# A change to a kernel

A Trainium2 kernel in raw Bass. Each change is traced through the code before it is run; then its result is given, and at the end why.

## The inputs

From the reference program:

~~~python
D_MODEL = 1024
BATCH = 1
SEQ = 1024
DEPTH = 1
SSM_WIDTH = D_MODEL // 2
SSM_GROUP = 16
SSM_GROUPS = SSM_WIDTH // SSM_GROUP
SSM_STATE = 64
N_HEADS = 8
HEAD_DIM = 64
ATTN_WIDTH = N_HEADS * HEAD_DIM
KV_DIM = HEAD_DIM
IDX_HEADS = 4
IDX_DIM = 64
INDEX_TOPK = 256
Q_BLOCK = 128
N_BRANCH = 2
D_FF = -(-8 * D_MODEL // (3 * 256)) * 256
RMS_EPS = 1e-6
DT_MIN = 1e-3
DT_MAX = 1e-1
IN_SIZES = (SSM_WIDTH, ATTN_WIDTH, KV_DIM, KV_DIM, IDX_HEADS * IDX_DIM, IDX_DIM, IDX_HEADS, N_BRANCH * D_MODEL)
IN_COLS = sum(IN_SIZES)
IN_SPLITS = tuple(int(s) for s in np.cumsum(IN_SIZES)[:-1])
DEPTH_2 = 2
SSD_HEAD_DIM = 64
SSD_WIDTH = D_MODEL
SSD_HEADS = SSD_WIDTH // SSD_HEAD_DIM
SSD_GROUPS = 4
SSD_STATE = 128
SSD_CONV = 4
SSD_CHUNK = 128
SSD_CONV_CH = SSD_WIDTH + 2 * SSD_GROUPS * SSD_STATE
DA_QK_DIM = 64
DA_V_DIM = 128
DA_HEADS = D_MODEL // DA_V_DIM
DA_QK_WIDTH = DA_HEADS * 2 * DA_QK_DIM
DA_WIDTH = DA_HEADS * DA_V_DIM
REL_BUCKETS = 32
REL_MAX_DIST = 128
def setup_inputs(seed=0):
    out = dict(first_inputs(seed))
    for name, value in second_inputs(seed + 1).items():
        if name != "x":
            out[name + "_2"] = value
    return out
def setup_inputs(seed=0):
    import zlib
    import numpy as np
    out = dict(_drawn_inputs(seed))
    spreads = {}
    factors = {'norm1_g': 3.127,
     'A_re': 8.0,
     'B_re': 3.105,
     'B_im': 3.172,
     'C_re': 3.15,
     'C_im': 3.205,
     'b_glu': 8.0,
     'q_norm_g': 8.0,
     'k_norm_g': 8.0,
     'idx_k_norm_g': 6.019}
    for name, (base, spread) in spreads.items():
        noise = np.random.default_rng([zlib.crc32(name.encode()), seed]).standard_normal(out[name].shape)
        drawn = base * np.exp(spread * noise) if base else spread * noise
        out[name] = __import__('jax').numpy.asarray(drawn.astype(out[name].dtype))
    for name, factor in factors.items():
        out[name] = (out[name] * factor).astype(out[name].dtype)
    return out
~~~

## The kernel

This version passes the check below. Parts that the changes do not touch are left out, as marked.

~~~python
from contextlib import ExitStack
import numpy as np
import concourse.bass as bass
from concourse import mybir
from concourse.alu_op_type import AluOpType as ALU
F32 = mybir.dt.float32
F32R = mybir.dt.float32r
U32 = mybir.dt.uint32
ACT = mybir.ActivationFunctionType
AX = mybir.AxisListType
P = 128
L = 1024
D = 1024
TT = L // P
KD = D // P
NC = 512
EPS = 1e-6
DMA = 16
HUGE = 1e30
class Place:
# ... lines 21 to 38 left out
            def _(pool):
                for first, end in runs:
                    pool.sem_clear(range(first, end))
# ... lines 42 to 45 left out
    def sem(self, name):
        sem = self.ctx.enter_context(self.nc.semaphore(f"{self.tag}_{name}"))
        self.numbers.append(sem.num)
        return sem
    def store_sem(self, name):
        return self.nc.alloc_semaphore(f"{self.tag}_{name}")
class Link:
    def __init__(self, eng, sem):
        self.eng, self.sem, self.base, self.n = eng, sem, 0, 0
# ... lines 55 to 77 left out
def pairs(eng, n, body):
# ... lines 79 to 93 left out
            def _(pool):
                pool.memset(ident[:, :], 0.0).then_inc(zero, 1)
                pool.wait_ge(zero, 1)
                pool.affine_select(out=ident[:, :], in_=ident[:, :], compare_op=ALU.not_equal, fill=1.0,
                                   base=0, pattern=[[-1, P]], channel_multiplier=1).then_inc(made, 1)
                pool.wait_ge(made, 1)
def norm_to_features(nc, tag, x, g, XT, ident):
    with Place(nc, tag) as pl:
# ... lines 102 to 108 left out
        ld = [pl.sem(f"x_loaded{t}") for t in range(TT)]
# ... lines 110 to 119 left out
        with nc.Block() as block:
            @block.sync
            def _(sp):
                for t in range(TT):
                    sp.dma_start(xin[:, t, :], x[t * P:(t + 1) * P, :]).then_inc(ld[t], DMA)
                    if t == 1:
                        sp.dma_start(gc[:, :], g.rearrange("(k p) -> p k", p=P),
                                     allow_slow_non_contiguous=True).then_inc(g_ld, DMA)
            @block.scalar
            def _(act):
                act.sem_inc(summed, 2)
                for t in range(TT):
                    act.wait_ge(ld[t], DMA)
# ... lines 133 to 136 left out
                def body(t, s, r):
                    act.wait_ge(gained, t + 3)
                    act.activation(XT[:, 0, :, bass.ds(t * P, P)], xg[:, s, :, :], ACT.Copy).then_inc(hi, 1)
                pairs(act, TT, body)
            @block.vector
            def _(dve):
# ... lines 143 to 157 left out
                def body(t, s, r):
                    if s == 0:
                        diagonal(t, 0)
                        diagonal(t + 1, 1)
                    gain(t, s)
                pairs(dve, TT, body)
            @block.gpsimd
            def _(pool):
                pool.sem_inc(stored, 2)
                def body(t, s, r):
                    pool.wait_ge(hi, t + 1)
                    pool.tensor_tensor(XT[:, 1, :, bass.ds(t * P, P)], xg[:, s, :, :],
                                       XT[:, 0, :, bass.ds(t * P, P)].bitcast(F32), ALU.subtract).then_inc(stored, 1)
                pairs(pool, TT, body)
# ... lines 172 to 182 left out
def project(nc, tag, XT, segments):
    G, B = 8, 4
    with Place(nc, tag) as pl:
# ... lines 186 to 192 left out
        out_st = pl.store_sem("out_stored")
        staged = pl.sem("stage_free")
        summed = pl.sem("group_summed")
        moved = pl.sem("group_moved")
        def each(eng, work):
            done = 0
            for seg in segments:
# ... lines 200 to 202 left out
                pairs(eng, chunks, lambda c, s, r: work(c + done, s, r + done // 2, c * width, width, seg))
                done += chunks
        with nc.Block() as block:
            @block.sync
            def _(sp):
                def body(c, s, r, col, width, seg):
                    sp.wait_ge(split, c + 1)
                    sp.dma_start(w[:, s, :, :width],
                                 seg[0].rearrange("(k p) n -> p k n", p=P)[:, :, bass.ds(col, width)]).then_inc(w_ld[s], DMA)
                each(sp, body)
# ... lines 213 to 215 left out
                def body(c, s, r, col, width, seg):
                    dve.wait_ge(w_ld[s], (r + 1) * DMA)
                    dve.wait_ge(summed, G * c + G)
                    dve.tensor_copy(ws[:, s, 0, :, :width], w[:, s, :, :width]).then_inc(rounded, 1)
                    dve.wait_ge(rounded, c + 1)
                    dve.tensor_tensor(ws[:, s, 1, :, :width], w[:, s, :, :width], ws[:, s, 0, :, :width].bitcast(F32),
                                      ALU.subtract).then_inc(split, 1)
                each(dve, body)
            @block.tensor
            def _(pe):
                pe.sem_inc(summed, 2 * G)
                def body(c, s, r, col, width, seg):
                    pe.wait_ge(split, c + 3)
                    for g in range(G):
                        pe.wait_ge(moved, c * G + g + 1)
# ... lines 231 to 240 left out
            def _(act):
                act.sem_inc(moved, B)
                def body(c, s, r, col, width, seg):
                    n = NC if seg[2] else width
                    for g in range(G):
                        act.wait_ge(summed, c * G + g + 1 + 2 * G)
                        act.wait_ge(staged, c * G + g + 1)
                        act.activation(stage[:, g % B, :n], acc[:, g % B, :n], seg[3]).then_inc(moved, 1)
                each(act, body)
            @block.gpsimd
            def _(pool):
                pool.sem_inc(staged, B)
                def body(c, s, r, col, width, seg):
                    n = NC if seg[2] else width
                    for g in range(G):
# ... lines 256 to 259 left out
                        pool.wait_ge(moved, c * G + g + 1 + B)
                        pool.dma_start(dst, stage[:, g % B, :n]).then_inc(out_st, DMA)
                        pool.wait_ge(out_st, (c * G + g + 1) * DMA)
                        pool.sem_inc(staged, 1)
                each(pool, body)
def reduce_tokens(nc, tag, AT, W, res, out):
# ... lines 266 to 270 left out
    with Place(nc, tag) as pl:
# ... lines 272 to 277 left out
        ld = [pl.sem(f"item_loaded{s}") for s in range(2)]
        res_ld = pl.store_sem("residual_loaded")
# ... lines 280 to 284 left out
        out_st = pl.store_sem("out_stored")
        def items(eng, h, body):
            def call(k, turn, j):
                i = h * KP + (k if turn is None else 1 + j)
                s = i % 2
                if turn is None:
# ... lines 291 to 300 left out
        with nc.Block() as block:
            @block.sync
            def _(sp):
                for h in range(2):
                    def body(k, i, s, before, first, last):
                        sp.wait_ge(split, i + 1)
                        sp.dma_start(a[:, s, :, :], Av[bass.ds(k, 1)].rearrange("i p k t -> (i p) k t")).then_inc(ld[s], DMA)
                        sp.dma_start(w[:, s, :, :], Wv[bass.ds(k, 1), :, :, h * NC:(h + 1) * NC].rearrange(
                            "i p k n -> (i p) k n")).then_inc(ld[s], DMA)
                    items(sp, h, body)
# ... lines 311 to 330 left out
            def _(act):
                for h in range(2):
                    def body(k, i, s, before, first, last):
                        act.wait_ge(ld[s], (before + 1) * 2 * DMA)
                        act.wait_ge(used, i + 1)
                        act.activation(sa[:, s, 0, :, :], a[:, s, :, :], ACT.Copy)
                        act.activation(sw[:, s, 0, :, :], w[:, s, :, :], ACT.Copy).then_inc(rounded, 1)
                    items(act, h, body)
# ... lines 339 to 341 left out
                def body(k, i, s, before, first, last):
                    dve.wait_ge(rounded, i + 1)
                    dve.tensor_tensor(sa[:, s, 1, :, :], a[:, s, :, :], sa[:, s, 0, :, :].bitcast(F32), ALU.subtract)
                    dve.tensor_tensor(sw[:, s, 1, :, :], w[:, s, :, :], sw[:, s, 0, :, :].bitcast(F32),
                                      ALU.subtract).then_inc(split, 1)
# ... lines 347 to 355 left out
            def _(pool):
                pool.dma_start(y[:, :, :], res.rearrange("(t p) n -> p t n", p=P)).then_inc(res_ld, DMA)
                for h in range(2):
                    for t in range(TT):
                        pool.wait_ge(added, h * TT + t + 1)
                        pool.dma_start(out[t * P:(t + 1) * P, h * NC:(h + 1) * NC],
                                       y[:, t, h * NC:(h + 1) * NC]).then_inc(out_st, DMA)
                pool.wait_ge(out_st, 2 * TT * DMA)
def swiglu_up(nc, tag, XT, Wg, Wu, hT):
    F = Wg.shape[1]
    CW = 2 * P
    chunks, G = F // CW, 4
    Wgv = Wg.rearrange("(k p) n -> p k n", p=P)
    Wuv = Wu.rearrange("(k p) n -> p k n", p=P)
    with Place(nc, tag) as pl:
# ... lines 371 to 381 left out
        gated = pl.sem("group_gated")
        out_st = pl.sem("out_stored")
        h_free = pl.sem("h_free")
        with nc.Block() as block:
            @block.sync
            def _(sp):
                def body(c, s, r):
                    sp.wait_ge(split, c + 1)
                    sp.dma_start(w[:, s, 0, :, :], Wgv[:, :, bass.ds(c * CW, CW)]).then_inc(w_ld[s], DMA)
                    sp.dma_start(w[:, s, 1, :, :], Wuv[:, :, bass.ds(c * CW, CW)]).then_inc(w_ld[s], DMA)
                pairs(sp, chunks, body)
            @block.tensor
            def _(pe):
                pe.sem_inc(summed, 2 * G)
                def body(c, s, r):
                    pe.wait_ge(split, c + 3)
                    for g in range(G):
                        m, half = g // 2, g % 2
                        pe.wait_ge(gated, c * G + g + 1)
# ... lines 401 to 404 left out
                pairs(pe, chunks, body)
            @block.scalar
            def _(act):
                act.sem_inc(h_free, 2)
                def body(c, s, r):
                    for g in range(G):
                        act.wait_ge(summed, c * G + g + 1 + 2 * G)
                        act.wait_ge(gated, c * G + g + 1)
                        act.activation(sil[:, g % 2, :], acc[:, g % 2, 0, :], ACT.Silu).then_inc(silu_done, 1)
                        act.wait_ge(gated, c * G + g + 3)
                        act.dma_start(hT[bass.ds(c * CW + (g // 2) * P, P), (g % 2) * NC:(g % 2 + 1) * NC],
                                      h[:, g % 2, :]).then_inc(out_st, DMA)
                        act.wait_ge(out_st, (c * G + g + 1) * DMA)
                        act.sem_inc(h_free, 1)
                pairs(act, chunks, body)
            @block.vector
            def _(dve):
                dve.sem_inc(gated, 2)
                def body(c, s, r):
                    for g in range(G):
                        dve.wait_ge(silu_done, c * G + g + 1)
                        dve.wait_ge(h_free, c * G + g + 1)
                        dve.tensor_tensor(h[:, g % 2, :], acc[:, g % 2, 1, :], sil[:, g % 2, :],
                                          ALU.mult).then_inc(gated, 1)
                pairs(dve, chunks, body)
            @block.gpsimd
            def _(pool):
                pool.sem_inc(split, 2)
                def body(c, s, r):
                    pool.wait_ge(w_ld[s], (r + 1) * 2 * DMA)
                    pool.wait_ge(summed, G * c + G)
                    pool.sem_inc(passed, 1)
                    pool.tensor_copy(ws[:, s, 0], w[:, s]).then_inc(rounded, 1)
                    pool.wait_ge(rounded, c + 1)
                    pool.tensor_tensor(ws[:, s, 1], w[:, s], ws[:, s, 0].bitcast(F32), ALU.subtract).then_inc(split, 1)
                pairs(pool, chunks, body)
def merge_branches(nc, tag, ysT, yaT, Ws, Wa, gT, mT):
    KS = 4
    G = 2 * KD
    with Place(nc, tag) as pl:
# ... lines 445 to 447 left out
        part = pl.sb("part", [P, 2, 2, NC])
        m = pl.sb("m", [P, 2, NC])
        acc = pl.ps("acc", [P, 2, 2, NC])
        in_ld = pl.sem("inputs_loaded")
        g_ld = [pl.sem(f"gates_loaded{s}") for s in range(2)]
# ... lines 453 to 459 stand in the diff
                for b, (Y, W) in enumerate(((ysT, Ws), (yaT, Wa))):
                    sp.dma_start(y[:, b, :, :], Y.rearrange("(k p) t -> p k t", p=P)).then_inc(in_ld, DMA)
                    sp.dma_start(w[:, b, :, :], W.rearrange("(k p) n -> p k n", p=P)).then_inc(in_ld, DMA)
                for i in range(G):
                    n, h, s = i // 2, i % 2, i % 2
                    sp.wait_ge(gated, i + 1)
# ... lines 466 to 469 left out
            def _(pe):
                pe.wait_ge(in_ld, 4 * DMA)
                for i in range(G):
                    n, h, s = i // 2, i % 2, i % 2
                    pe.wait_ge(gated, i + 1)
# ... lines 475 to 480 left out
            def _(dve):
                dve.sem_inc(gated, 2)
                for i in range(G):
# ... lines 484 to 486 left out
                    dve.wait_ge(merged, i + 1)
                    dve.tensor_tensor(part[:, s, :, :], acc[:, s, :, :], g[:, s, :, :], ALU.mult).then_inc(gated, 1)
            @block.gpsimd
# ... lines 490 to 501 stand in the diff
S_C = L // S_T
S_W = S_GROUPS * S_CH
def s5_branch(nc, tag, p1, prm, ident, outT):
    with Place(nc, tag) as pl:
# ... lines 506 to 678 left out
            def _(pool):
                pool.memset(MT[:, :, :], 0.0).then_inc(pl_pool, 1)
                pool.wait_ge(pl_pool, 1)
        made = pl.sem("group_made")
        moved = pl.sem("group_moved")
# ... lines 684 to 686 left out
        with nc.Block() as block:
            @block.tensor
            def _(pe):
                for n, (kind, i) in enumerate(groups):
                    b = n % 4
                    if n >= 4:
                        pe.wait_ge(moved, n - 3)
# ... lines 694 to 708 left out
            def _(act):
                for n, (kind, i) in enumerate(groups):
# ... lines 711 to 720 left out
                    act.activation(dst, src, ACT.Copy).then_inc(moved, 1)
            @block.sync
            def _(sp):
                sp.wait_ge(moved, len(groups))
                for s in range(S_T):
                    sp.dma_start(MT[s * S_CH:(s + 1) * S_CH, :, s * S_CH:P],
                                 K16[:, :, 0:P - s * S_CH]).then_inc(shifted, DMA)
                sp.wait_ge(shifted, S_T * DMA)
# ... lines 729 to 740 left out
            def _(sp):
                sp.dma_start(dsk[:, :], prm["D_skip"].partition_broadcast(P)).then_inc(d_ld, DMA)
            @block.gpsimd
            def _(pool):
                pool.wait_ge(d_ld, DMA)
                pool.tensor_tensor(uc[:, :, :], uc[:, :, :], dsk[:, :].unsqueeze(1).to_broadcast([P, S_T, S_W]),
                                   ALU.mult).then_inc(skip, 1)
                pool.wait_ge(skip, 1)
# ... lines 749 to 760 left out
            def _(act):
                for n in range(8):
                    act.wait_ge(win, n + 1)
                    i = n % 4
                    act.activation(w[:, n // 4, 4 * i:4 * i + 4, :], acc[:, n, :, :], ACT.Copy).then_inc(w_mv, 1)
# ... lines 766 to 795 left out
        yT = t1_yT = pl.sb("yT", [P, 4, L])
# ... lines 797 to 807 left out
        gated = pl.sem("gated")
        out_st = pl.store_sem("out_stored")
        with nc.Block() as block:
            @block.sync
            def _(sp):
                sp.dma_start(wg[:, :, :], prm["w_glu"].rearrange("(k p) n -> p k n", p=P)).then_inc(glu_ld, DMA)
                sp.dma_start(bg[:, :], prm["b_glu"].rearrange("(k p) -> p k", p=P),
                             allow_slow_non_contiguous=True).then_inc(glu_ld, DMA)
# ... lines 816 to 871 left out
            def _(pool):
                for i in range(8):
                    n, h = i // 2, i % 2
                    pool.wait_ge(gated, i + 1)
                    pool.dma_start(outT[n * P:(n + 1) * P, h * NC:(h + 1) * NC],
                                   yT[:, n, h * NC:(h + 1) * NC]).then_inc(out_st, DMA)
                pool.wait_ge(out_st, 8 * DMA)
A_H, A_D = 8, 64
# ... lines 880 to 886 left out
def sparse_prepare(nc, tag, p1, gains, F, V, wi, ident):
    R = WI0 + I_H - Q0
    NH = A_H + 2
    with Place(nc, tag) as pl:
# ... lines 891 to 896 left out
        ld = [pl.sem(f"rows_loaded{s}") for s in range(2)]
# ... lines 898 to 917 left out
                def body(t, s, r):
                    sp.wait_ge(scaled, t + 1)
                    sp.dma_start(row[:, s, :], p1[bass.ds(t * P, P), Q0:Q0 + R]).then_inc(ld[s], DMA)
# ... lines 921 to 924 left out
                def body(t, s, r):
                    pool.wait_ge(ld[s], (r + 1) * DMA)
                    pool.wait_ge(mean, t + 1)
                    for q0, n, c in ((0, A_H, 0), (A_H, 1, K0 - Q0), (A_H + 1, 1, KI0 - Q0)):
                        v = row[:, s, c:c + n * A_D].rearrange("p (h d) -> p h d", d=A_D)
                        last = pool.tensor_tensor(sq[:, s, q0:q0 + n, :], v, v, ALU.mult)
                    last.then_inc(squared, 1)
# ... lines 932 to 979 left out
                def body(t, s, r):
                    pe.wait_ge(scaled, t + 3)
                    pe.wait_ge(stored, t + 1)
                    for k in range(8):
                        last = pe.transpose(pT[:, s, k, :], xs[:, s, k, :], ident[:, :])
                    last.then_inc(turned, 1)
                pairs(pe, TT, body)
def masks_and_gates(nc, tag, F, wi, M, XT, Wg, gT):
    FIRST = TOPK // P
    CW, G, B = 2 * P, 4, 4
# ... lines 990 to 998 left out
    with Place(nc, tag) as pl:
# ... lines 1000 to 1016 left out
        passed_sp = pl.sem("passed_sync")
# ... lines 1018 to 1023 left out
        moved = pl.sem("group_moved")
        staged = pl.sem("stage_free")
        out_st = pl.sem("out_stored")
# ... lines 1027 to 1032 left out
        with nc.Block() as block:
            @block.sync
            def _(sp):
                def load(c, s):
                    sp.dma_start(w[:, s, :, :], Wv[:, :, bass.ds(c * CW, CW)]).then_inc(w_ld[s], DMA)
                def store(c):
                    for g in range(G):
                        sp.wait_ge(moved, c * G + g + 1 + B)
                        sp.sem_inc(passed_sp, 1)
                        sp.dma_start(gT[bass.ds(c * CW + (g // 2) * P, P), (g % 2) * NC:(g % 2 + 1) * NC],
                                     stage[:, g % B, :]).then_inc(out_st, DMA)
                        sp.wait_ge(out_st, (c * G + g + 1) * DMA)
# ... lines 1045 to 1048 left out
                def body(c, s, r):
                    sp.wait_ge(split, c + 1)
                    sp.sem_inc(passed_sp, 1)
                    load(c + 2, s)
                    store(c)
                pairs(sp, chunks - 2, body)
                store(chunks - 2)
                store(chunks - 1)
            @block.tensor
            def _(pe):
# ... lines 1059 to 1070 left out
                def gates_of(c, s):
                    pe.wait_ge(split, c + 1)
                    for g in range(G):
                        m, h = g // 2, g % 2
                        pe.wait_ge(moved, c * G + g + 1)
# ... lines 1076 to 1079 left out
            def _(act):
                act.sem_inc(moved, B)
# ... lines 1082 to 1089 left out
                def gates_of(c, s):
                    for g in range(G):
                        act.wait_ge(summed, c * G + g + 1 + 2 * G)
                        act.wait_ge(staged, c * G + g + 1)
                        act.activation(stage[:, g, :], g_acc[:, g, :], ACT.Sigmoid).then_inc(moved, 1)
# ... lines 1095 to 1178 left out
def sparse_attend(nc, tag, F, V, M, ident, yT):
    PAIRS = A_H // 2
    N = 2 * TT
    with Place(nc, tag) as pl:
# ... lines 1183 to 1185 left out
        S = pl.sb("S", [P, 4, L])
# ... lines 1187 to 1201 left out
        passed_sp = pl.sem("passed_sync")
# ... lines 1203 to 1207 left out
        moved = pl.sem("exp_moved")
# ... lines 1209 to 1214 left out
        out_st = pl.store_sem("out_stored")
        with nc.Block() as block:
            @block.sync
            def _(sp):
                def body(h, s, r):
                    sp.wait_ge(x_split, h + 1)
                    sp.sem_inc(passed_sp, 1)
                    for rows in (slice(0, A_D), slice(A_D, P)):
                        for a in range(2):
                            sp.dma_start(raw[rows, a:a + 1, :], F[a * A_D:(a + 1) * A_D, bass.ds(h, 1), :]).then_inc(raw_ld, DMA)
                pairs(sp, PAIRS, body)
            @block.gpsimd
            def _(pool):
# ... lines 1228 to 1238 left out
                def body(h, s, r):
                    subtract(h, s)
                    pool.wait_ge(o_mv, (h + 1) * TT + 1)
                    pool.dma_start(yT[bass.ds(h * P, P), :], yo[:, :]).then_inc(out_st, DMA)
                    pool.wait_ge(out_st, (h + 1) * DMA)
                    pool.sem_inc(yo_free, 1)
                pairs(pool, PAIRS, body)
            @block.tensor
            def _(pe):
# ... lines 1248 to 1251 left out
                def body(h, s, r):
                    def logits(i):
                        n, qb, a = h * N + i, i // 2, i % 2
                        pe.wait_ge(masked, n + 1)
                        for c in range(0, (qb + 1) * P, NC):
                            k = min(NC, (qb + 1) * P - c)
                            for part in range(2):
                                mm = pe.matmul(pS[:, a, c // NC, 0:k], X[:, s, a, qb * P:(qb + 1) * P], K[:, part, c:c + k],
                                               start=part == 0, stop=part == 1)
                        mm.then_inc(dots, 1)
                    def turn(i):
                        n, qb, a = h * N + i, i // 2, i % 2
                        pe.wait_ge(expd, n + 5)
                        pe.wait_ge(moved, n + 1)
# ... lines 1266 to 1268 left out
                    def values(i):
                        n, qb, a = h * N + i, i // 2, i % 2
                        pe.wait_ge(moved, n + 2)
# ... lines 1272 to 1293 left out
                pairs(pe, PAIRS, body)
            @block.vector
            def _(dve):
# ... lines 1297 to 1335 left out
                pairs(dve, PAIRS, body)
            @block.scalar
            def _(act):
                act.sem_inc(expd, 4)
                act.sem_inc(moved, 1)
# ... lines 1341 to 1344 left out
                def body(h, s, r):
# ... lines 1346 to 1353 left out
                    def move(i):
# ... lines 1355 to 1357 left out
                        act.activation(ET[:, a, 0:qb + 1, :], pE[:, 0:qb + 1, :], ACT.Copy).then_inc(moved, 1)
# ... lines 1359 to 1364 left out
                pairs(act, PAIRS, body)
CONV = 4
# ... lines 1367 to 1369 left out
def conv_silu(nc, tag, tile0, tiles, xbcT, cw, cb, ident, featT, tok):
    with Place(nc, tag) as pl:
        x = pl.sb("x", [P, 2, CONV - 1 + L])
# ... lines 1373 to 1375 left out
        w = pl.sb("w", [P, tiles, CONV])
        b = pl.sb("b", [P, tiles])
        pT = pl.ps("pT", [P, 2, TT, P])
        w_ld = pl.sem("weights_loaded")
        ld = [pl.sem(f"x_loaded{s}") for s in range(2)]
        conved = pl.sem("conv_done")
        chain = pl.sem("dve")
        pad = pl.sem("padded")
# ... lines 1384 to 1391 stand in the diff
            def _(sp):
                rows = slice(tile0 * P, (tile0 + tiles) * P)
                for k in range(CONV):
                    sp.dma_start(w[:, :, k], cw[k, rows].rearrange("(c p) -> p c", p=P),
# ... lines 1396 to 1405 stand in the diff
                dve.memset(x[:, :, 0:CONV - 1], 0.0).then_inc(pad, 1)
                dve.wait_ge(pad, 1)
                dve.wait_ge(w_ld, (CONV + 1) * DMA)
                link = Link(dve, chain)
                def body(c, s, r):
                    if s == 0:
                        link.turn(r, 2 * (CONV - 1))
                    dve.wait_ge(ld[s], (r + 1) * DMA)
                    dve.wait_ge(act_d, c + 1)
                    link(dve.tensor_scalar(y[:, s, :], x[:, s, 0:L], w[:, bass.ds(c, 1), 0], b[:, bass.ds(c, 1)],
                                           ALU.mult, ALU.add))
                    for k in range(1, CONV):
                        ins = dve.scalar_tensor_tensor(y[:, s, :], x[:, s, k:k + L], w[:, bass.ds(c, 1), k], y[:, s, :],
                                                       ALU.mult, ALU.add)
                        if k < CONV - 1:
                            link(ins)
                        else:
                            ins.then_inc(conved, 1)
                    if s == 1:
                        link.end(tiles // 2)
                pairs(dve, tiles, body)
            @block.scalar
            def _(act):
                act.sem_inc(act_d, 2)
                act.sem_inc(moved, 2)
                def body(c, s, r):
                    act.wait_ge(conved, c + 3)
                    act.wait_ge(turned, c + 1)
                    act.wait_ge(free, c + 1)
                    act.activation(f[:, s, :], y[:, s, :], ACT.Silu).then_inc(act_d, 1)
                    act.wait_ge(turned, c + 3)
                    act.activation(t[:, s, :, :], pT[:, s, :, :], ACT.Copy).then_inc(moved, 1)
                pairs(act, tiles, body)
            @block.tensor
            def _(pe):
                pe.sem_inc(turned, 2)
                def body(c, s, r):
                    pe.wait_ge(act_d, c + 3)
                    pe.wait_ge(moved, c + 1)
                    for k in range(TT):
# ... lines 1446 to 1464 stand in the diff
    DT, EA, DS, EL, NA, A0 = range(KINDS)
    with Place(nc, tag) as pl:
        tri = pl.sb("tri", [P, P])
        neg = pl.sb("neg", [P, P])
        ones = pl.sb("ones", [P, P])
        pr = pl.sb("pr", [P, KINDS, NCH, H2])
        v = pl.sb("v", [P, 3, NCH, H2])
        hd = pl.sb("hd", [P, 4, H2])
        nw = pl.sb("nw", [P, KD])
        ps0 = pl.ps("ps0", [P, 2, NCH * H2])
# ... lines 1475 to 1484 left out
        with nc.Block() as block:
            @block.sync
            def _(sp):
                sp.dma_start(pr[:, DT, :, :], dt.rearrange("(c p) h -> p c h", p=P)).then_inc(loaded, DMA)
                for i, n in ((0, "dt_bias"), (1, "A_log"), (3, "D")):
                    sp.dma_start(hd[:, i, :], prm[n].partition_broadcast(P)).then_inc(loaded, DMA)
                sp.dma_start(nw[:, :], prm["norm_w"].rearrange("(k p) -> p k", p=P),
                             allow_slow_non_contiguous=True).then_inc(loaded, DMA)
                sp.wait_ge(loaded, 5 * DMA)
# ... lines 1494 to 1504 left out
            def _(dve):
                link = Link(dve, chain)
                dve.wait_ge(loaded, 5 * DMA)
                link(dve.tensor_tensor(v[:, 0, :, :], pr[:, DT, :, :], hd[:, 0, :].unsqueeze(1).to_broadcast([P, NCH, H2]),
# ... lines 1509 to 1514 left out
                dve.tensor_tensor(pr[:, A0, :, :], pr[:, DT, :, :], hd[:, 2, :].unsqueeze(1).to_broadcast([P, NCH, H2]),
# ... lines 1516 to 1537 left out
            def _(pe):
                pe.wait_ge(made, 5)
                pe.wait_ge(a_in, 1)
                pe.matmul(ps0[:, 0, :], tri[:, :], p2[A0], start=True, stop=True, skip_group_check=True).then_inc(sums, 1)
                pe.matmul(ps0[:, 1, :], ones[:, :], p2[A0], start=True, stop=True, skip_group_check=True).then_inc(sums, 1)
# ... lines 1543 to 1547 left out
        R = pl.sb("R", [P, 2, 4, P])
# ... lines 1549 to 1556 left out
        YT = pl.sb("YT", [P, KD, P])
# ... lines 1558 to 1562 left out
        ld = [pl.sem(f"chunk_loaded{s}") for s in range(2)]
# ... lines 1564 to 1578 left out
        y2 = pl.sem("gated")
        sq = pl.sem("squares_summed")
        mn = pl.sem("mean_ready")
        rt = pl.sem("root_ready")
        iv = pl.sem("inverse_ready")
# ... lines 1584 to 1590 stand in the diff
            return a.unsqueeze(2).to_broadcast([P, H2, P2])
        def heads(a):
            return a.rearrange("p (h q) -> p h q", q=P2)
# ... lines 1594 to 1609 stand in the diff
                    pool.wait_ge(cop, c + 1)
                    if s == 1:
                        pool.wait_ge(rS, 4 * c)
                    else:
# ... lines 1614 to 1616 left out
                    pool.wait_ge(ld[s], (r + 1) * 3 * DMA)
                    pool.wait_ge(yd, c + 1)
                    pool.tensor_tensor(heads(Xd[:, :]), heads(X[:, s, 0:X2]), bc64(cp[:, s, DT, :]), ALU.mult).then_inc(xd, 1)
                    pool.wait_ge(xd, c + 1)
                    pool.wait_ge(ns, c + 1)
                    pool.tensor_tensor(heads(Xs[:, :]), heads(Xd[:, :]), bc64(cp[:, s, DS, :]), ALU.mult).then_inc(xs, 1)
                    pool.tensor_tensor(heads(XD[:, :]), heads(X[:, s, 0:X2]), bc64(hd[:, 3, :]), ALU.mult).then_inc(xs, 1)
# ... lines 1624 to 1634 stand in the diff
                pe.sem_inc(yd, 1)
                pe.sem_inc(ns, 1)
                pe.sem_inc(tr, 4)
                def body(c, s, r):
                    pe.wait_ge(ld[s], (r + 1) * 3 * DMA)
                    pe.wait_ge(yt, c + 1)
                    for g in range(G2):
                        mm = pe.matmul(pCB[:, g, :], BC[:, s, g, :], BC[:, s, G2 + g, :], start=True, stop=True,
# ... lines 1643 to 1648 stand in the diff
                                  stop=True).then_inc(rS, 1)
                    pe.wait_ge(stt, c + 1)
                    for g in range(G2):
                        mm = pe.matmul(pYo[:, g * 256:(g + 1) * 256], BC[:, s, G2 + g, :], ST[:, g * 256:(g + 1) * 256],
# ... lines 1653 to 1668 left out
                    for h in range(2):
# ... lines 1670 to 1672 left out
                        mm.then_inc(tr, 1)
                pairs(pe, NCH, body)
            @block.scalar
            def _(act):
# ... lines 1677 to 1687 left out
                    act.wait_ge(mn, c + 1)
                    act.activation(sm[:, 2:3], sm[:, 1:2], ACT.Sqrt).then_inc(rt, 1)
                pairs(act, NCH, body)
            @block.vector
# ... lines 1692 to 1697 stand in the diff
                dve.sem_inc(stt, 1)
                def body(c, s, r):
                    if s == 0:
                        link.turn(r, 4)
# ... lines 1702 to 1716 left out
                    dve.wait_ge(tr, 2 * c + 4)
# ... lines 1718 to 1731 left out
                    dve.wait_ge(yt_free, c + 1)
                    for h in range(2):
                        dve.wait_ge(tr, 2 * c + h + 5)
                        dve.tensor_tensor(YT[:, 4 * h:4 * h + 4, :], pR[:, h, :, :],
                                          nw[:, 4 * h:4 * h + 4].unsqueeze(2).to_broadcast([P, 4, P]),
                                          ALU.mult).then_inc(ev, 1)
                    if s == 1:
                        link.end(NCH // 2)
                pairs(dve, NCH, body)
# ... lines 1741 to 1754 left out
def diff_bias(nc, tag, rel_bias, one_hot, skew, near, far, lam, lam_src):
    with Place(nc, tag) as pl:
# ... lines 1757 to 1769 left out
        moved = pl.sem("row_moved")
# ... lines 1771 to 1774 left out
        with nc.Block() as block:
            @block.sync
            def _(sp):
# ... lines 1778 to 1781 left out
                sp.wait_ge(moved, D_H)
# ... lines 1783 to 1791 left out
            def _(dve):
# ... lines 1793 to 1804 left out
                dve.wait_ge(moved, D_H)
                link(dve.tensor_copy(far[:, :].unsqueeze(2), rows[:, :, 0:1]))
            @block.tensor
            def _(pe):
                pe.wait_ge(wided, 1)
                for h in range(D_H):
                    if h >= 2:
                        pe.wait_ge(moved, h - 1)
                    pe.matmul(acc[:, h % 2, 0:SKEW], wide[:, h, :], oh[:, :], start=True, stop=True).then_inc(ready, 1)
            @block.scalar
            def _(act):
                for h in range(D_H):
                    act.wait_ge(ready, h + 1)
                    act.activation(rows[:, h, :], acc[:, h % 2, 0:SKEW], ACT.Copy).then_inc(moved, 1)
                act.wait_ge(dot, 1)
                act.activation(ls[:, 2:4], ls[:, 0:2], ACT.Exp).then_inc(expd, 1)
def diff_attend(nc, tag, qkT, vg, near, far, lam, subln, ident, yT):
    N = 2 * TT
    with Place(nc, tag) as pl:
# ... lines 1824 to 1827 left out
        S = pl.sb("S", [P, 2, 2, L])
# ... lines 1829 to 1835 left out
        YT = pl.sb("YT", [P, TT, P])
# ... lines 1837 to 1849 left out
        passed_sp = pl.sem("passed_sync")
# ... lines 1851 to 1859 left out
        moved = pl.sem("moved")
# ... lines 1861 to 1870 left out
        yt_free = pl.sem("YT_free")
        out_st = pl.store_sem("out_stored")
# ... lines 1873 to 1878 left out
        with nc.Block() as block:
            @block.sync
            def _(sp):
                sp.dma_start(sw[:, :], subln.rearrange("(p o) -> p o", o=1), allow_slow_non_contiguous=True).then_inc(w_ld, DMA)
                def body(h, s, r):
                    sp.wait_ge(x_split, h + 1)
                    sp.sem_inc(passed_sp, 1)
# ... lines 1886 to 1891 left out
                    sp.sem_inc(passed_sp, 1)
# ... lines 1893 to 1895 left out
                pairs(sp, D_H, body)
            @block.gpsimd
            def _(pool):
                pool.sem_inc(x_split, 1)
                pool.sem_inc(gat, 2)
                pool.sem_inc(yt_free, 1)
# ... lines 1902 to 1919 left out
                def store(h):
                    pool.wait_ge(h_mv, 2 * h + 3)
                    pool.dma_start(yT[bass.ds(h * P, P), :], YT[:, :, :].rearrange("p a b -> p (a b)")).then_inc(out_st, DMA)
                    pool.wait_ge(out_st, (h + 1) * DMA)
                    pool.sem_inc(yt_free, 1)
                def body(h, s, r, first, last):
# ... lines 1926 to 1934 left out
                    if not first:
                        store(h - 1)
# ... lines 1937 to 1940 left out
                store(D_H - 1)
            @block.tensor
            def _(pe):
# ... lines 1944 to 1946 left out
                def logits(h, s, qb):
                    if qb == 0:
                        pe.wait_ge(x_split, h + 2)
                    for a in range(2):
                        n = h * N + 2 * qb + a
                        pe.wait_ge(masked, n + 1)
                        for c in range(0, (qb + 1) * P, NC):
                            k = min(NC, (qb + 1) * P - c)
                            for part in range(2):
                                mm = pe.matmul(pS[:, a, c // NC, 0:k], X[:, s, a, qb * P:(qb + 1) * P],
                                               X[:, s, 2 + 2 * part + a, c:c + k], start=part == 0, stop=part == 1)
                        mm.then_inc(dots, 1)
                def values(h, s, r, qb):
# ... lines 1960 to 1962 left out
                    pe.wait_ge(moved, m + 2)
# ... lines 1964 to 1968 left out
                def turn(h, qb):
                    m = h * TT + qb
                    pe.wait_ge(comb, m + 3)
                    pe.wait_ge(moved, m + 1)
# ... lines 1973 to 1977 left out
                def turn_head(h, s, i):
                    pe.wait_ge(gat, h + 3)
                    pe.wait_ge(h_mv, 2 * h + i + 1)
                    if i == 0:
                        pe.wait_ge(moved, (h + 1) * TT + 1)
# ... lines 1983 to 2140 left out
def linear_recurrence(nc, tag, qfT, ig, lower, masks, norm_w, ident, yT):
    K = LEVELS + 1
    C = TT
    assert K == C
    with Place(nc, tag) as pl:
# ... lines 2146 to 2152 left out
        G = pl.sb("G", [P, 2, C, R_D])
# ... lines 2154 to 2168 left out
        YT = pl.sb("YT", [P, C, P])
# ... lines 2170 to 2189 left out
            def _(pool):
                for x in (AT, QL, KL):
                    pool.memset(x[:], 0.0).then_inc(set_up, 1)
                pool.memset(first[:, :], 1.0).then_inc(set_up, 1)
                pool.wait_ge(set_up, 4)
                pool.memset(first[:, :].rearrange("p (c t) -> p c t", t=P)[:, :, 0:1], 0.0).then_inc(set_up, 1)
                pool.wait_ge(set_up, 5)
# ... lines 2197 to 2209 left out
            def _(act):
                act.wait_ge(l_in, 1)
                act.activation(lw[:, 0:2, :], lw[:, 0:2, :], ACT.Exp).then_inc(l_ex, 1)
# ... lines 2213 to 2219 left out
        ds = pl.sem("exponents_ready")
# ... lines 2221 to 2241 left out
        yt_free = pl.sem("YT_free")
        out_st = pl.sem("out_stored")
        passed_sp = pl.sem("passed_sync")
# ... lines 2245 to 2471 left out
def norm_tokens(nc, tag, x, g, out):
    with Place(nc, tag) as pl:
# ... lines 2474 to 2477 left out
        ld = [pl.sem(f"x_loaded{t}") for t in range(TT)]
# ... lines 2479 to 2484 left out
        out_st = pl.sem("out_stored")
# ... lines 2486 to 2520 left out
def build_program(nc, a, out):
# ... lines 2522 to 2525 left out
    ysT, yaT, mT = scratch("y_ssm", S_W, L), scratch("y_att", A_H * A_D, L), scratch("merged", D, L)
    x1, hT, x2 = scratch("x1", L, D), scratch("hidden", a["w_ffn_gate"].shape[2], L), scratch("x2", L, D)
    z, xbcT, dt = scratch("z", L, X2), scratch("xbc", XB2 + G2 * N2, L), scratch("dt", L, H2)
    xbt, bcT = scratch("x_b", L, 2 * X2), scratch("b_c", 2 * G2 * N2, L)
    qkT, vg, skew = scratch("q_k", 2 * D, L), scratch("v_g", L, 2 * D), scratch("skew", P * D_H * SKEW)
    yT, x3 = scratch("y_even", 2 * D, L), scratch("x3", L, D)
# ... lines 2532 to 2616 left out
~~~

## The check

Each version is built for the chip and then run in the instruction-level simulator with its race detector on. The run must end, and the outputs must be finite and agree with the reference within bounds. A version can fail by a data race, a semaphore race, a deadlock, NaN or inf, wrong values, a read of memory that it has not written, or a refusal by the build. The simulator fills memory that was never written with NaN and refuses most reads of bytes that still belong to an earlier tile. The race detector takes semaphore waits and drains, with what follows from them, as order. Queue order serves between TensorE's matmuls and transposes, except in the row-tile case below; on another engine it does not order a compute instruction's write after an earlier compute instruction's read, whatever the distance. It also counts as data races, when nothing orders them, two engines on one PSUM bank and 32-partition quadrant, reads included; two matmuls from different row tiles of one tiling mode into one bank and quadrant; and two Pool instructions in which different Q7 cores both read or both write the same 16 partitions, the cores being counted from each operand's start partition. A wait on an engine's compute instruction covers its earlier compute instructions. Most reads of SBUF or PSUM bytes last written under another tensor's name are refused, padding included.

## Change 1, to the kernel above

~~~diff
--- before.py
+++ after.py
@@ -453,7 +453,7 @@
         summed = pl.sem("group_summed")
         gated = pl.sem("group_gated")
         merged = pl.sem("group_merged")
-        out_st = pl.store_sem("out_stored")
+        out_st = [pl.sem(f"out_stored{s}") for s in range(2)]
         with nc.Block() as block:
             @block.sync
             def _(sp):
@@ -490,12 +490,19 @@
             def _(pool):
                 pool.sem_inc(merged, 2)
                 for i in range(G):
+                    s = i % 2
+                    pool.wait_ge(gated, i + 3)
+                    if i >= 2:
+                        pool.wait_ge(out_st[s], i // 2 * DMA)
+                    pool.tensor_tensor(m[:, s, :], part[:, s, 0, :], part[:, s, 1, :], ALU.add).then_inc(merged, 1)
+            @block.scalar
+            def _(act):
+                for i in range(G):
                     n, h, s = i // 2, i % 2, i % 2
-                    pool.wait_ge(gated, i + 3)
-                    pool.tensor_tensor(m[:, s, :], part[:, s, 0, :], part[:, s, 1, :], ALU.add).then_inc(merged, 1)
-                    pool.wait_ge(merged, i + 3)
-                    pool.dma_start(mT[n * P:(n + 1) * P, h * NC:(h + 1) * NC], m[:, s, :]).then_inc(out_st, DMA)
-                    pool.wait_ge(out_st, (i + 1) * DMA)
+                    act.wait_ge(merged, i + 3)
+                    act.dma_start(mT[n * P:(n + 1) * P, h * NC:(h + 1) * NC], m[:, s, :]).then_inc(out_st[s], DMA)
+                for s in range(2):
+                    act.wait_ge(out_st[s], G // 2 * DMA)
 S_GROUPS, S_CH, S_N = 32, 16, 64
 S_J = S_GROUPS // 2
 S_T = 8
@@ -1384,8 +1391,9 @@
         act_d = pl.sem("silu_done")
         turned = pl.sem("transposed")
         moved = pl.sem("moved")
-        out_st = pl.store_sem("out_stored")
+        out_st = pl.sem("out_stored")
         free = pl.sem("outputs_free")
+        passed_sp = pl.sem("passed_sync")
         copies = 1 + (featT is not None)
         with nc.Block() as block:
             @block.sync
@@ -1396,10 +1404,30 @@
                                  allow_slow_non_contiguous=True).then_inc(w_ld, DMA)
                 sp.dma_start(b[:, :], cb[rows].rearrange("(c p) -> p c", p=P),
                              allow_slow_non_contiguous=True).then_inc(w_ld, DMA)
+                sp.sem_inc(free, 2)
+                def load(c, s):
+                    sp.dma_start(x[:, s, CONV - 1:], xbcT[bass.ds((tile0 + c) * P, P), :]).then_inc(ld[s], DMA)
+                def store(c, s):
+                    if featT is not None:
+                        sp.wait_ge(act_d, c + 3)
+                        sp.sem_inc(passed_sp, 1)
+                        sp.dma_start(featT[bass.ds(c * P, P), :], f[:, s, :]).then_inc(out_st, DMA)
+                    sp.wait_ge(moved, c + 3)
+                    sp.sem_inc(passed_sp, 1)
+                    sp.dma_start(tok[:, bass.ds((tile0 + c) * P, P)].rearrange("(k p) n -> p k n", p=P),
+                                 t[:, s, :, :]).then_inc(out_st, DMA)
+                    sp.wait_ge(out_st, (c + 1) * copies * DMA)
+                    sp.sem_inc(free, 1)
+                load(0, 0)
+                load(1, 1)
                 def body(c, s, r):
-                    sp.wait_ge(conved, c + 1)
-                    sp.dma_start(x[:, s, CONV - 1:], xbcT[bass.ds((tile0 + c) * P, P), :]).then_inc(ld[s], DMA)
-                pairs(sp, tiles, body)
+                    sp.wait_ge(conved, c + 3)
+                    sp.sem_inc(passed_sp, 1)
+                    load(c + 2, s)
+                    store(c, s)
+                pairs(sp, tiles - 2, body)
+                store(tiles - 2, 0)
+                store(tiles - 1, 1)
             @block.vector
             def _(dve):
                 dve.sem_inc(conved, 2)
@@ -1446,19 +1474,6 @@
                         mm = pe.transpose(pT[:, s, k, :], f[:, s, k * P:(k + 1) * P], ident[:, :])
                     mm.then_inc(turned, 1)
                 pairs(pe, tiles, body)
-            @block.gpsimd
-            def _(pool):
-                pool.sem_inc(free, 2)
-                def body(c, s, r):
-                    if featT is not None:
-                        pool.wait_ge(act_d, c + 3)
-                        pool.dma_start(featT[bass.ds(c * P, P), :], f[:, s, :]).then_inc(out_st, DMA)
-                    pool.wait_ge(moved, c + 3)
-                    pool.dma_start(tok[:, bass.ds((tile0 + c) * P, P)].rearrange("(k p) n -> p k n", p=P),
-                                   t[:, s, :, :]).then_inc(out_st, DMA)
-                    pool.wait_ge(out_st, (c + 1) * copies * DMA)
-                    pool.sem_inc(free, 1)
-                pairs(pool, tiles, body)
 def ssd_mixer(nc, tag, dt, xbt, bcT, z, prm, ident, yT):
     NCH = TT
     KINDS = 6
@@ -1584,7 +1599,8 @@
         yn = pl.sem("normed")
         tr = pl.sem("transposed")
         ev = pl.sem("features_moved")
-        out_st = pl.store_sem("out_stored")
+        out_st = pl.sem("out_stored")
+        passed_sp = pl.sem("passed_sync")
         yt_free = pl.sem("YT_free")
         chain2 = pl.sem("dve2")
         def bc64(a):
@@ -1594,16 +1610,31 @@
         with nc.Block() as block:
             @block.sync
             def _(sp):
-                def body(c, s, r):
-                    sp.wait_ge(tr, 2 * c + 2)
+                sp.sem_inc(yt_free, 1)
+                def load(c, s):
                     sp.dma_start(X[:, s, :], xbt[bass.ds(c * P, P), 0:XB2]).then_inc(ld[s], DMA)
                     sp.dma_start(BC[:, s, :, :], bcT[:, bass.ds(c * P, P)].rearrange("(g n) l -> n g l", n=P)
                                  ).then_inc(ld[s], DMA)
                     sp.dma_start(Z[:, s, :], z[bass.ds(c * P, P), :]).then_inc(ld[s], DMA)
-                pairs(sp, NCH, body)
+                def store(c):
+                    sp.wait_ge(ev, 2 * c + 3)
+                    sp.sem_inc(passed_sp, 1)
+                    sp.dma_start(yT[:, bass.ds(c * P, P)].rearrange("(k p) l -> p k l", p=P), YT[:, :, :]
+                                 ).then_inc(out_st, DMA)
+                    sp.wait_ge(out_st, (c + 1) * DMA)
+                    sp.sem_inc(yt_free, 1)
+                load(0, 0)
+                load(1, 1)
+                def body(c, s, r):
+                    sp.wait_ge(tr, 2 * c + 6)
+                    sp.sem_inc(passed_sp, 1)
+                    load(c + 2, s)
+                    store(c)
+                pairs(sp, NCH - 2, body)
+                store(NCH - 2)
+                store(NCH - 1)
             @block.gpsimd
             def _(pool):
-                pool.sem_inc(yt_free, 1)
                 def body(c, s, r):
                     pool.wait_ge(tr, 2 * c + 2)
                     pool.tensor_copy(cp[:, s, :, :].unsqueeze(2), pr[:, :, bass.ds(c, 1), :]).then_inc(cop, 1)
@@ -1624,11 +1655,6 @@
                     pool.wait_ge(xs, 2 * c + 2)
                     pool.wait_ge(yt, c + 2)
                     pool.tensor_tensor(Y[:, :], Y[:, :], XD[:, :], ALU.add).then_inc(y1, 1)
-                    pool.wait_ge(ev, 2 * c + 2)
-                    pool.dma_start(yT[:, bass.ds(c * P, P)].rearrange("(k p) l -> p k l", p=P), YT[:, :, :]
-                                   ).then_inc(out_st, DMA)
-                    pool.wait_ge(out_st, (c + 1) * DMA)
-                    pool.sem_inc(yt_free, 1)
                 pairs(pool, NCH, body)
             @block.tensor
             def _(pe):
@@ -1643,6 +1669,7 @@
                                        skip_group_check=True)
                     mm.then_inc(cbS, 1)
                     pe.wait_ge(ta, c + 1)
+                    pe.wait_ge(ev, 2 * c + 1)
                     for i in range(G2):
                         pe.wait_ge(msk, 4 * c + i + 1)
                         pe.matmul(pR[:, i % 2, :, :], ones[:, :], TA[:, 4 * i:4 * i + 4, :], start=True,
@@ -1692,6 +1719,7 @@
             def _(dve):
                 dve.sem_inc(msk, 2)
                 dve.sem_inc(sc, 2)
+                dve.sem_inc(ev, 1)
                 dve.sem_inc(yt, 1)
                 link = Link(dve, chain2)
                 link(dve.memset(ST[:, :], 0.0))
~~~

### Trace

**Step 1. Hunks in order.**
- merge_branches, semaphores: `out_st` becomes two cleared semaphores, one per slot of `m`.
- merge_branches, Pool and ScalarE: Pool keeps the add into `m[:, s, :]`. The stores to `mT` move to a new ScalarE stream.
- conv_silu, semaphores: `out_st` becomes `pl.sem`; `passed_sp` is new.
- conv_silu, sync: two loads ahead, then load c+2 and store c. `free` is now seeded here, and the Pool stream is gone.
- ssd_mixer, semaphores: the same two edits.
- ssd_mixer, sync: seeds `yt_free`, loads X, BC and Z two ahead, and stores `YT`.
- ssd_mixer, Pool: loses its `yt_free` seed, the `ev` wait, the store and the `out_st` wait.
- ssd_mixer, TensorE: gains `pe.wait_ge(ev, 2 * c + 1)` before the `pR` matmuls.
- ssd_mixer, VectorE: seeds `ev` with 1.

**Step 2. merge_branches slots.** G = 16, and `merged` starts at 2, so item i leaves it at i+3.
- i=0: Pool needs `gated` 3 and writes m[0]. ScalarE waits for `merged` 3 and stores on out_st[0].
- i=2: Pool waits for out_st[0] ≥ 16, which is store 0.
- i=9: out_st[1] ≥ 64, stores 1, 3, 5 and 7.
- i=14: out_st[0] ≥ 112, seven stores.
- ScalarE ends on 8*16 = 128 for each slot, the eight stores of each.

Can two stores share one semaphore in flight? Store i+2 needs `merged` i+5, which Pool gives only after its wait for store i. So one store is in flight per semaphore, as the Trainium skill's DMA page asks.

**Step 3. `part` and the removed Pool wait.** Pool no longer waits for `merged` after its add. VectorE item i+2 rewrites part[s] after `dve.wait_ge(merged, i + 1)`, which is i+3 in terms of item i, so the add has finished. ScalarE reads m only after `merged` i+3, and that count also covers earlier Pool adds. A DMA from SBUF to DRAM is legal on the ScalarE queue. No cast is visible, though the dtype of mT stands in a left-out line.

**Step 4. conv_silu loads.** `conved` starts at 2 and tile c leaves c+3. load(0) and load(1) fill columns from 3 on, while the pad memset writes columns 0 to 2, so they are disjoint. Body c=0 waits for `conved` 3, then loads tile 2 into slot 0. Body c=5 waits for 8 and loads tile 7 into slot 1. VectorE consumed `ld[s]` before the final increment of conv c, so each ld semaphore has one load in flight. The call sites are left out. The feature array `b_c` has eight tiles' rows, which fits an even count of eight.

**Step 5. conv_silu stores.** Does a slot get rewritten early?
- ScalarE tile c needs `free` ≥ c+1. The value is 2 plus the finished stores, so stores 0 to c-2 are done.
- Store c reads f after `act_d` c+3 and t after `moved` c+3, both of them tile c's own counts.
- Then `out_st` ≥ (c+1)*copies*16 is every DMA issued so far, so no partial count is used.
- The tail runs tiles 6 and 7 for eight tiles, and 8*copies*16 is the last wait.

This closes without the old Pool block.

**Step 6. conv_silu cycle.** Merging loads and stores on one queue could deadlock. Body c first needs conv c, which needs load c (body c-2, issued before its store) and Silu c-2, which needs store c-4. Store c needs Silu c and the transposes of c, which need store c-2. Every edge points backwards, so there is no cycle.

**Step 7. ssd_mixer sync side.** `tr` starts at 4, and chunk c leaves 2c+6. Body c=0 waits for 6 and loads chunk 2. Body c=5 waits for 16 and loads chunk 7. The old form, load c at 2c+2, is the same distance. `ev` is 1+2(c+1) = 2c+3 after chunk c, matching `sp.wait_ge(ev, 2 * c + 3)`. Store 0 at 3, store 3 at 9, store 7 at 17. VectorE's `yt_free` ≥ c+1 is one seed plus c stores, so the single `YT` is safe.

**Step 8. pR.** The old Pool wait held TA of chunk c behind chunk c-1's evacuation of `pR`, and with it the new `pR` matmuls. Now TensorE waits for `ev` 2c+1: c=0 gives 1 (seed), c=1 gives 3 (both halves of chunk 0), c=7 gives 15. That keeps the banks from being overwritten or shared with a VectorE read. The chunk c-1 evacuation needs store c-2, which needs nothing from TensorE's chunk c, so no cycle forms.

**Step 9. Pool running ahead.** Without the wait for its store, Pool may enter chunk c while chunk c-1 is still being gated.
- `cp[s]`: written after `tr` 2c+2. Pool also passed `yt` c+1 in the previous chunk, an instruction of VectorE's chunk c-1, which covers VectorE's chunk c-2 reads.
- `Xd`: `yd` c+1 means the matmul of chunk c-1 has read it. `Xs`: `ns` c+1 likewise.
- `XD`: Pool waits for no semaphore from its reader before the write. The add `Y + XD` of chunk c-1 is on Pool, and queue order does not put a write after an earlier read. The next chunk's `tensor_copy` carries `.then_inc(cop, 1)`, and `pool.wait_ge(cop, c + 1)` precedes the `XD` write. A wait on that later Pool instruction covers the earlier add, so the question closes.
- `TA`: for s=1 the wait `rS` ≥ 4c covers chunk c-1's four matmuls. The branch for s=0 is left out and is not guessed at.
- `Y`: Pool touches it again only after the next `yt`.

**Step 10. X, BC, Z and `ev` users.** Load c+2 follows the transposes of chunk c. Those follow gating and `y1`, and `y1` is after Pool's reads of X. TensorE's BC reads precede its own transposes. Another wait on `ev` in a left-out line would now be one short, but none is printed.

**Step 11. Semaphore life and legality.** The `out_st` semaphores now serve only SP or ScalarE DMAs and are waited to their full count before the block ends, so the clear finds nothing in flight. Sources are SBUF and destinations DRAM. The Trainium skill's DMA page refuses only cast and accumulate on these queues, and it reads a float32r source as float32. Last-dimension runs are at least 128 elements.

**Step 12. Weighing.** No fault was found. The riskiest new access is Pool's `XD` write one chunk ahead, closed by `pool.wait_ge(cop, c + 1)`. Next is the reuse of `pR`, closed by `pe.wait_ge(ev, 2 * c + 1)`. What remains is the hidden s=0 branch for `TA` and any hidden wait on `ev`. The forecast is that the version passes.

Verdict before the run: it passes the check (chance of passing: 83 in 100).

### Result

The version passed the check.

## Why change 1 passed

A near version failed with a data race:

~~~text
PsumBankConflict: PSUM bank conflict (core 0): DVE READ(ssd_pR) and the earlier PE WRITE(ssd_pR) both use PSUM bank 2, partitions 0-31, and nothing orders them: the earlier instruction is PE instruction #9527 and engine DVE is only synchronized with PE instructions through #9518.
Prior Instruction I-14247 :  PE Matmult wait:S[ssd_sums_masked]>=R[PE_tmp_14244] out=[dt.float32@ssd_pR_set:[[1024, 128], [1, 512]]] in=[dt.float32@ssd_TA_set:[[2048, 128], [1, 512]], dt.float32@ssd_ones_set:[[128, 128], [1, 128]]] start_tensor_calc=True stop_tensor_calc=True tile_size=(128, 128) tile_position=(0, 0)  update:S[ssd_sums_ready]++1
[cut]
~~~

From that version to this one:

~~~diff
--- before.py
+++ after.py
@@ -1618,5 +1618,5 @@
                     sp.dma_start(Z[:, s, :], z[bass.ds(c * P, P), :]).then_inc(ld[s], DMA)
                 def store(c):
-                    sp.wait_ge(ev, 2 * c + 2)
+                    sp.wait_ge(ev, 2 * c + 3)
                     sp.sem_inc(passed_sp, 1)
                     sp.dma_start(yT[:, bass.ds(c * P, P)].rearrange("(k p) l -> p k l", p=P), YT[:, :, :]
@@ -1670,4 +1670,5 @@
                     mm.then_inc(cbS, 1)
                     pe.wait_ge(ta, c + 1)
+                    pe.wait_ge(ev, 2 * c + 1)
                     for i in range(G2):
                         pe.wait_ge(msk, 4 * c + i + 1)
@@ -1719,4 +1720,5 @@
                 dve.sem_inc(msk, 2)
                 dve.sem_inc(sc, 2)
+                dve.sem_inc(ev, 1)
                 dve.sem_inc(yt, 1)
                 link = Link(dve, chain2)
~~~

The weakest place is `pR`. ssd_mixer's TensorE writes the sums from `TA` there, before they are masked, and VectorE later reads the same tensor, after the `tr` waits, to fill `YT`. Before the change, Pool held `pool.wait_ge(ev, 2 * c + 2)` at the end of each chunk. Pool's work for the next chunk, and likely `TA` with it (its fill is in left-out lines), came after VectorE's evacuation. The change takes that wait away.

What remains is not enough. `msk` is seeded with 2, so the waits `4 * c + 1` and `4 * c + 2` are met by chunk c-1's increments, and both halves of `pR` can be rewritten while VectorE still reads them. The near version lacks the `ev` wait, and its message shows this: a PE matmul from `ssd_TA` waiting on `ssd_sums_masked`, a DVE read of `ssd_pR`, bank 2, partitions 0-31, with DVE synchronised only through PE #9518, not #9527.

Here `pe.wait_ge(ev, 2 * c + 1)` with the seed `dve.sem_inc(ev, 1)` requires 1, 3, ... 15, that is, both evacuations of chunk c-1. The store's threshold moves to `2 * c + 3` for the same seed. The rule, that two engines on one PSUM bank and quadrant need an order, comes from the message and from the Trainium skill's PSUM page, which calls the overlap a hardware error. The near version on a chip: not run.

The trace in hindsight. The forecast was right, and step 8 decided it: it names the removed Pool wait as the old protection of `pR` and recounts `ev` as 1, 3 and 15, which match the code. Step 7's thresholds 3, 9 and 17 for the stores also match. Step 8 leaves out that the seed of 2 on `msk` makes the first two sum matmuls free to run. Steps 9 and 10 rested on left-out lines for the s=0 branch of `TA`, for gating and for other waits on `ev`; the pass settles these doubts for the simulator only. Step 3's dtype of `mT` is settled by the build.

To carry over. When a store and its wait move off an engine, list what that wait also ordered through later work on the engine, above all PSUM reuse by TensorE, and recount every threshold on a semaphore that gains a seed.
